# A change to a kernel

A Trainium2 kernel in raw Bass for eight cores. Each change is traced through the code before it is run; then its result is given, and at the end why.

## The inputs

From the reference program:

~~~python
D_MODEL = 1024
BATCH = 2
SEQ = 8192
DEPTH = 1
HEAD_DIM = 64
GRID_W = 64
NA_HEADS = 8
NA_KH_MAX = 8
NA_KW = 16
NA_QCB = NA_KW
NA_SPAN = 2 * NA_KW
SW_HEADS = 8
SW_KV_HEADS = 2
SW_WINDOW = 128
SW_BLOCK = 128
T5_BUCKETS = 32
T5_MAX_DIST = 128
FFN_HIDDEN = -(-8 * D_MODEL // (3 * 256)) * 256
A_W = NA_HEADS * HEAD_DIM
B_QW = SW_HEADS * HEAD_DIM
B_KVW = SW_KV_HEADS * HEAD_DIM
IN_WIDTHS = [A_W, A_W, A_W, B_QW, B_KVW, B_KVW, D_MODEL, D_MODEL]
IN_WIDTH = sum(IN_WIDTHS)
IN_SPLITS = list(np.cumsum(IN_WIDTHS)[:-1])
RMS_EPS = 1e-6
NEG_INF = -1e30
def setup_inputs(seed: int = 0) -> dict:
    key = jax.random.key(seed)
    ks = jax.random.split(key, 18)
    f32 = jnp.float32
    def w(k, shape, fan_in):
        return jax.random.normal(k, shape, f32) * fan_in ** -0.5
    def gain(k, shape):
        return 1.0 + 0.05 * jax.random.normal(k, shape, f32)
    return {
        "x": jax.random.normal(ks[0], (BATCH, SEQ, D_MODEL), f32),
        "norm_mix": gain(ks[1], (DEPTH, D_MODEL)),
        "w_in": w(ks[2], (DEPTH, D_MODEL, IN_WIDTH), D_MODEL),
        "q_norm_a": gain(ks[3], (DEPTH, HEAD_DIM)),
        "k_norm_a": gain(ks[4], (DEPTH, HEAD_DIM)),
        "rpb_a": 0.1 * jax.random.normal(ks[5], (DEPTH, 2 * NA_KH_MAX - 1, 2 * NA_KW - 1, NA_HEADS), f32),
        "q_norm_b": gain(ks[6], (DEPTH, HEAD_DIM)),
        "k_norm_b": gain(ks[7], (DEPTH, HEAD_DIM)),
        "sink_b": 1.0 + 0.5 * jax.random.normal(ks[8], (DEPTH, SW_HEADS), f32),
        "t5_table": 0.1 * jax.random.normal(ks[9], (T5_BUCKETS, SW_HEADS), f32),
        "w_branch_a": w(ks[10], (DEPTH, A_W, D_MODEL), A_W),
        "w_branch_b": w(ks[11], (DEPTH, B_QW, D_MODEL), B_QW),
        "w_out": w(ks[12], (DEPTH, D_MODEL, D_MODEL), D_MODEL),
        "norm_ffn": gain(ks[13], (DEPTH, D_MODEL)),
        "w_gate": w(ks[14], (DEPTH, D_MODEL, FFN_HIDDEN), D_MODEL),
        "w_up": w(ks[15], (DEPTH, D_MODEL, FFN_HIDDEN), D_MODEL),
        "w_down": w(ks[16], (DEPTH, FFN_HIDDEN, D_MODEL), FFN_HIDDEN),
    }
~~~

## The kernel

This version passes the check below. Parts that the changes do not touch are left out, as marked.

~~~python
import numpy as np
import concourse.bass as bass
import concourse.mybir as mybir
from concourse.bass_utils import run_bass_kernel_spmd
F32 = mybir.dt.float32
BF16 = mybir.dt.bfloat16
AF = mybir.ActivationFunctionType
ALU = mybir.AluOpType
AX = mybir.AxisListType
NCORES = 8
D = 1024
T = 8192
TOK = 2048
NT = 16
NE = 20
FF = 2816
NFC = 22
NEG = -30000.0
EPS = 1e-6
HS = 4 * 20 * 16
MYBASE = 17920
SB_TOP = 229376
TOTAL = SB_TOP - MYBASE
_TILE_ORDER = np.arange(128).reshape(2, 8, 8).transpose(1, 0, 2).reshape(128)
def _t5_bucket(rel):
    half = 16
    max_exact = 8
    ret = (rel > 0).astype(np.int32) * half
    n = np.abs(rel)
    large = max_exact + (np.log(np.maximum(n, 1) / max_exact)
                         / np.log(128 / max_exact) * (half - max_exact)).astype(np.int32)
    large = np.minimum(large, half - 1)
    return ret + np.where(n < max_exact, n, large)
# ... lines 34 to 57 left out
def _build_tabB(t5):
    out = np.full((3, 128, 8, 128), NEG, dtype=np.float32)
    k = _TILE_ORDER[:, None]
    q = _TILE_ORDER[None, :]
    for jb in range(3):
        rel = (jb - 1) * 128 + k - q
        ok = np.abs(rel) <= 128
        vals = t5[_t5_bucket(rel), :]
        vals = np.where(ok[:, :, None], vals, np.float32(NEG))
        out[jb] = np.transpose(vals, (0, 2, 1))
    return np.ascontiguousarray(np.transpose(out, (1, 0, 2, 3)).reshape(128, 3 * 1024))
def build_program():
    nc = bass.Bass("TRN2", target_bir_lowering=False)
    PE, DVE, ACT, POOL, SP = nc.tensor, nc.vector, nc.scalar, nc.gpsimd, nc.sync
    def din(name, shape, dt=F32):
        return nc.dram_tensor(name, list(shape), dt, kind="ExternalInput").ap()
    xe = din("xe", [NE * 128, D])
    w_grp = {"vA": din("w_va", [128, 4096]), "kA": din("w_ka", [128, 4096]), "qA": din("w_qa", [128, 4096]),
             "qB": din("w_qb", [128, 4096]), "kvB": din("w_kvb", [128, 2048])}
    gmix = din("gmix", [1, D])
    gffn = din("gffn", [1, D])
# ... lines 79 to 86 left out
    out = nc.dram_tensor("out", [TOK, D], F32, kind="ExternalOutput").ap()
    gts = nc.dram_tensor("gts", [4, 8, 128, 1024], BF16).ap()
    vscr = nc.dram_tensor("vscr", [10, 8, 2, 16, 520], BF16).ap()
    def at(name, shape, dt, rel):
        nbytes = int(np.prod(shape[1:])) * (4 if dt == F32 else 2)
        assert rel % 32 == 0, (name, rel)
        assert rel + nbytes <= TOTAL, (name, rel, nbytes, TOTAL)
        return nc.alloc_sbuf_tensor_at(name, list(shape), dt, offset=MYBASE + rel)
    QAT = at("QAT", [128, NT, 4, 128], BF16, 0)
    QBT = at("QBT", [128, NT, 4, 128], BF16, 16384)
    hT = at("hT", [128, 8, TOK], BF16, 32768)
    KBT = at("KBT", [128, 18 * 128], BF16, 65536)
    VB = at("VB", [128, 18, 2, 65], BF16, 70144)
    tabBsb = at("tabBsb", [128, 3, 1024], BF16, 74848)
    ZA = 80992
    tabAsb = at("tabAsb", [128, 6 * HS], BF16, ZA)
    KAT = at("KAT", [128, 4, NE * 128], BF16, ZA + 15360)
    Z1 = ZA + 35840
    CB = TOTAL - 5216
    gvec = at("gvec", [128, D], F32, CB)
    ident = at("ident", [128, 128], BF16, CB + 4096)
    SM = CB + 4096 + 256
# ... lines 109 to 120 left out
    assert SM + 832 <= TOTAL
    Wsb = {"vA": at("WvA", [128, 8, 512], BF16, Z1), "kA": at("WkA", [128, 8, 512], BF16, Z1 + 8192),
           "kvB": at("WkvB", [128, 8, 256], BF16, Z1 + 16384)}
    xt = [at("xt%d" % i, [128, D], F32, 4096 * i) for i in range(8)]
    grow = at("grow", [1, D], F32, Z1 + 20480)
    onesrow = at("onesrow", [1, 128], F32, Z1 + 24576)
    hTh = at("hTh", [128, 8, 512], BF16, Z1 + 36864)
    hb = [at("hb%d" % i, [128, D], BF16, Z1 + 25600 + 2048 * i) for i in range(4)]
    NV = 5
    vst = [at("vst%d" % i, [128, 8, 65], BF16, Z1 + (51200 + 1056 * i if i < 3 else 33792 + 1056 * (i - 3)))
           for i in range(NV)]
    ZQ = Z1 + 54368
    Wsb["qA"] = at("WqA", [128, 8, 512], BF16, ZQ)
    Wsb["qB"] = at("WqB", [128, 8, 512], BF16, ZQ + 8192)
    ZS = ZQ + 16384
    sq = [at("sq%d" % i, [128, 16, 65], F32, ZS + 4160 * i) for i in range(2)]
    qn = [at("qn%d" % i, [128, 1024], BF16, ZS + 8320 + 2048 * i) for i in range(3)]
    qq = [at("qq%d" % i, [128, 1024], BF16, Z1 + 12288 + 2048 * i) for i in range(4)]
    TAIL = ZS + 16384
# ... lines 140 to 143 left out
    VA = [at("VA%d" % i, [128, 10, 520], BF16, Z1 + 10400 * i) for i in range(2)]
    PT = [at("PT%d" % i, [128, 4, 320], BF16, Z1 + 20800 + 2560 * i) for i in range(6)]
    PR = [at("PR%d" % i, [128, 768], BF16, Z1 + 36160 + 1536 * i) for i in range(3)]
    ot = [at("ot%d" % i, [128, 256], BF16, Z1 + 40768 + 512 * i) for i in range(2)]
    ZG = Z1 + 42080
# ... lines 149 to 153 left out
    WY = [at("WY%d" % i, [128, 8, 128], BF16, wy_at[i]) for i in range(8)]
    ZB = ZA
# ... lines 156 to 158 left out
    ZO = ZB + 18432
    Wout = at("Wout", [128, 8, D], BF16, ZO)
    ZX = ZO + 16384
    xt2 = [at("xt2_%d" % i, [128, D], F32, ZX + 4096 * i) for i in range(4)]
    ZL = ZX + 16384
    gl = [at("gl%d" % i, [128, 1024], BF16, ZL + 2048 * i) for i in range(6)]
    ZF = ZL + 12288
# ... lines 166 to 173 left out
    WGU = [at("WGU%d" % j, [128, 2, 8, 128], BF16, gu_at[j]) for j in range(NFC)]
# ... lines 175 to 181 left out
    WD = [at("WD%d" % j, [128, D], BF16, d_at[j]) for j in range(NFC)]
    ps = nc.alloc_psum_tensor("ps", [128, 4096], F32)
    def bank(k, n=1):
        return ps[:, 512 * k:512 * (k + n)]
    def bankbf(k, n=1):
        return ps[:, 512 * k:512 * (k + n)].bitcast(BF16)
    def sem(name):
        return nc.alloc_semaphore(name)
    s_setp, s_ident, s_ones = sem("setp"), sem("ident"), sem("ones")
    s_xld = [sem("xld%d" % i) for i in range(8)]
    s_gv, s_cst, s_gbc = sem("gv"), sem("cst"), sem("gbc")
# ... lines 193 to 196 left out
    s_xtr, s_hT = sem("xtr"), sem("hT")
    s_vmm, s_vev, s_vone, s_scale = sem("vmm"), sem("vev"), sem("vone"), sem("scale")
    s_vst = [sem("vst%d" % i) for i in range(NV)]
    s_proj, s_vb, s_sq, s_red = sem("proj"), sem("vb"), sem("sq"), sem("red")
    s_rstd, s_qn, s_ttr, s_turn = sem("rstd"), sem("qn"), sem("ttr"), sem("turn")
    s_tab, s_zero = sem("tab"), sem("zero")
# ... lines 203 to 205 left out
    s_recA, s_nA, s_otA, s_oA = sem("recA"), sem("nA"), sem("otA"), sem("oA")
    s_wg = [sem("wg%d" % i) for i in range(4)]
    s_gmm, s_tanh, s_sig = sem("gmm"), sem("tanh"), sem("sig")
    s_gst = [sem("gst%d" % i) for i in range(3)]
    s_sB, s_expB, s_mulB, s_pvB = sem("sB"), sem("expB"), sem("mulB"), sem("pvB")
    s_denB, s_recB, s_nB, s_otB, s_oB = sem("denB"), sem("recB"), sem("nB"), sem("otB"), sem("oB")
    s_xwy = [sem("xwy%d" % i) for i in range(8)]
    s_wout = sem("wout")
    s_gl = [sem("gl%d" % i) for i in range(6)]
    s_xl2 = [sem("xl2_%d" % i) for i in range(4)]
    s_st2 = [sem("st2_%d" % i) for i in range(4)]
    s_ya, s_yb, s_t1, s_t2, s_yadd = sem("ya"), sem("yb"), sem("t1"), sem("t2"), sem("yadd")
    s_xmm, s_res, s_sq2, s_var2, s_rs2 = sem("xmm"), sem("res"), sem("sq2"), sem("var2"), sem("rs2")
    s_h2, s_h2tr, s_h2T = sem("h2"), sem("h2tr"), sem("h2T")
    s_wgu = [sem("wgu%d" % j) for j in range(11)]
    s_wd = [sem("wd%d" % j) for j in range(6)]
    s_gu, s_silu, s_u, s_dmm, s_fin = sem("gu"), sem("silu"), sem("u"), sem("dmm"), sem("fin")
    s_x2l = [sem("x2l%d" % i) for i in range(2)]
    s_ost = [sem("ost%d" % i) for i in range(2)]
    SPAN = [0, 8, 24, 32]
    CBS = (0, 3, 1, 2)
    VAR = [0, 1, 1, 2]
    NA, NB, NGATE = 80, 48, 64
    unitsA = [(hh, cb, kt) for cb in CBS for hh in range(2) for kt in range(10)]
    KAv = KAT[:].rearrange("p a (k b x c) -> p a k b x c", b=8, x=2, c=16)
    NXP = 6
    VONES = (0, 1, 5, 6, 18, 19)
    def hT_of(e):
        if 2 <= e <= 17:
            return hT, (e - 2) * 128
        return hTh, (e if e < 2 else e - 16) * 128
    def width(m):
        return 1024 if m >= NE else 640 if 1 <= m <= 18 else 512
    def proj_bank(m):
        return (2, 0, 6, 4)[(m - NE) % 4] if m >= NE else 4 if m == 19 else 2 * (m % 2)
    def quads(kt):
        return max(kt - 2, 0), min(kt, 7)
    def pv_unit(j):
        return 10 * (j // 4) + 3 + 2 * (j % 4)
    PV_AT = {n: [j for j in range(32) if pv_unit(j) + 2 == n] for n in range(NA + NB)}
    OT_AT = {n: [j for j in range(32) if pv_unit(j) + 4 == n] for n in range(NA + NB)}
    GMM_AT = {n: range(24 + 3 * n, 27 + 3 * n) for n in range(NA)}
    GMM_AT.update({NA + n: range(264 + 248 * n // NB, 264 + 248 * (n + 1) // NB) for n in range(NB)})
    GATE_AT = {n: [m // 8 for m in GMM_AT[n] if m % 8 == 7] for n in range(NA + NB)}
    LEAD = 3
    FRONT = {e: e + LEAD for e in range(13)}
    FRONT.update({14: 16, 16: 17, 18: 18, 19: 19})
    def gate_bank(g):
        return 2 + g if g < 2 else 6 + g % 2
    NG = 8
    STEPS = [("Y", 0, c) for c in range(8)] + [("Y", 1, 0), ("Y", 1, 1)]
    for x in range(22):
        STEPS += [("X", x // 2, x % 2), ("Y", (10 + x) // 8, (10 + x) % 8)]
    STEPS += [("X", 11, 0), ("X", 11, 1)]
    for j in range(NG):
        STEPS += [("G", 0, j), ("X", 12 + j // 2, j % 2)]
    H2_AT = {STEPS.index(("X", t, 1)) + 2: t for t in range(NT)}
    TR_AT = {STEPS.index(("X", t, 1)) + 5: t for t in range(NT)}
    AFTER = {u: ([(0, j) for j in range(NG, NFC)] if u == 0 else [(u, j) for j in range(NFC)]) for u in range(4)}
    def pe_program():
        def x_turn(e):
            if e == 0:
                PE.wait_ge(s_ident, 1)
            PE.wait_ge(s_hs, e + 1)
            if e > 0:
                PE.wait_ge(s_hT, e)
            pT = bankbf(4)
            for c in range(8):
                ins = PE.transpose(out=pT[:, c * 128:(c + 1) * 128], in_=hb[e % 4][:, c * 128:(c + 1) * 128],
                                   identity=ident[:])
            ins.then_inc(s_xtr, 1)
        def project(e, group, pb):
            src, c0 = hT_of(e)
            for c in range(8):
                if e == 0 and group == "vA" and c == 4:
                    PE.wait_ge(s_vA2, 16)
                ins = PE.matmul(pb, lhsT=src[:, c, c0:c0 + 128], rhs=Wsb[group][:, c, :], start=(c == 0), stop=(c == 7))
            return ins
        def v_group(e):
            PE.wait_ge(s_hT, e + 1)
            if e == 0:
                PE.wait_ge(s_w["vA"], 16)
            if e >= 2:
                PE.wait_ge(s_vev, e - 1)
            project(e, "vA", bank(6 + e % 2)).then_inc(s_vmm, 1)
        def k_group(e):
            bk = proj_bank(e)
            if e == 0:
                PE.wait_ge(s_w["kA"], 16)
            if e == 19:
                PE.wait_ge(s_hT, NE)
            elif e >= 2:
                PE.wait_ge(s_qn, e - 1)
            ins = project(e, "kA", bank(bk))
            if width(e) == 640:
                if e == 1:
                    PE.wait_ge(s_w["kvB"], 16)
                ins = project(e, "kvB", bank(bk + 1)[:, 0:256])
            ins.then_inc(s_proj, 1)
        def turn(m):
            pT = bankbf(5)
            PE.wait_ge(s_qn, m + 1)
            if m > 0:
                PE.wait_ge(s_turn, m)
            for c in range(width(m) // 128):
                ins = PE.transpose(out=pT[:, c * 128:(c + 1) * 128], in_=qn[m % 3][:, c * 128:(c + 1) * 128],
                                   identity=ident[:])
            ins.then_inc(s_ttr, 1)
        def q_group(tt):
            bk = proj_bank(NE + tt)
            if tt == 0:
                PE.wait_ge(s_hT, NE)
                PE.wait_ge(s_qn, 18)
                PE.wait_ge(s_w["qA"], 32)
            elif tt == 1:
                PE.wait_ge(s_qn, 19)
            elif tt == 2:
                PE.wait_ge(s_vev, NE)
            elif tt == 3:
                PE.wait_ge(s_qn, 20)
                PE.wait_ge(s_turn, 20)
            else:
                PE.wait_ge(s_qn, NE + tt - 3)
            project(tt + 2, "qA", bank(bk))
            if tt == 0:
                PE.wait_ge(s_w["qB"], 32)
            project(tt + 2, "qB", bank(bk + 1)).then_inc(s_proj, 1)
        def scores_A(n):
            hh, cb, kt = unitsA[n]
            q0, q1 = quads(kt)
            nq = 64 * (q1 - q0 + 1)
            b0 = 2 * (n % 2)
            if n == 0:
                PE.wait_ge(s_qn, 34)
            elif n == 1:
                PE.wait_ge(s_tanh, 2)
            else:
                PE.wait_ge(s_expA, n - 1)
# ... lines 344 to 379 left out
        def turn_A(j):
            pT = bankbf(4 + j % 2)[:, 528:784]
            PE.wait_ge(s_nA, j + 1)
            for c in range(2):
                ins = PE.transpose(out=pT[:, c * 128:(c + 1) * 128], in_=ot[j % 2][:, c * 128:(c + 1) * 128],
                                   identity=ident[:])
            ins.then_inc(s_otA, 1)
# ... lines 387 to 393 left out
                    PE.wait_ge(s_qn, 35 if g >= 2 else 33)
                else:
                    PE.wait_ge(s_tanh, g - 1)
            ins = PE.matmul(bank(gate_bank(g)), lhsT=wgr[q % 4][:, c, :], rhs=hT[:, c, u * 512:(u + 1) * 512],
                            start=(c == 0), stop=(c == 7))
            if c == 7:
                ins.then_inc(s_gmm, 1)
        def gate(g):
            for m in range(8 * g, 8 * g + 8):
                gate_product(m)
        def scores_B(n):
            t, j = n // 3, n % 3
            b0 = 2 * (n % 2)
            if n < 2:
                PE.wait_ge(s_expA, 79 + n)
            else:
                PE.wait_ge(s_expB, n - 1)
            for g in range(2):
                ins = PE.matmul(bank(b0 + g), lhsT=KBT[g * 64:(g + 1) * 64, (t + j) * 128:(t + j + 1) * 128],
                                rhs=QBT[g * 64:(g + 1) * 64, t], start=True, stop=True)
            ins.then_inc(s_sB, 1)
        def values_B(t):
            if t == 0:
                PE.wait_ge(s_oA, 32)
                PE.wait_ge(s_vb, 18)
                PE.wait_ge(s_scale, 3)
            else:
                PE.wait_ge(s_oB, t)
            for j in range(3):
                n = 3 * t + j
                PE.wait_ge(s_mulB, n + 1)
                for h in range(8):
                    g = h // 4
                    ins = PE.matmul(bank(4 + g)[:, 65 * (h % 4):65 * (h % 4) + 65],
                                    lhsT=PTb[n % 6][:, h * 128:(h + 1) * 128], rhs=VB[:, t + j, g, :],
                                    start=(j == 0 and h % 4 == 0), stop=(j == 2 and h % 4 == 3))
            ins.then_inc(s_pvB, 1)
        def turn_B(t):
            PE.wait_ge(s_nB, t + 1)
            for r in range(4):
                pT = bankbf(4 + r // 2)[:, 528 + (r % 2) * 128:528 + (r % 2) * 128 + 128]
                ins = PE.transpose(out=pT, in_=otb[t % 2][:, r * 128:(r + 1) * 128], identity=ident[:])
            ins.then_inc(s_otB, 1)
        def branch(u, c):
            k = 8 * u + c
            if c == 0:
                PE.wait_ge(s_oB, 4 * u + 4)
            if u == 0:
                PE.wait_ge(s_xwy[c], 32 if c < NXP else 16)
            if k < 2:
                PE.wait_ge(s_expB, 47)
# ... lines 445 to 473 left out
        def h2_turn(t):
            PE.wait_ge(s_h2, t + 1)
            if t < 2:
                PE.wait_ge(s_oB, 16)
            else:
                PE.wait_ge(s_h2T, t - 1)
            pT = bankbf(4 + t % 2)
            for c in range(8):
                ins = PE.transpose(out=pT[:, c * 128:(c + 1) * 128], in_=h2b[t % 2][:, c * 128:(c + 1) * 128],
                                   identity=ident[:])
            ins.then_inc(s_h2tr, 1)
        def gate_up(u, j):
            s, k = j % 2, NFC * u + j
            if k == 0:
                PE.wait_ge(s_t1, 32)
            elif k == 1:
                PE.wait_ge(s_t2, 32)
            else:
                PE.wait_ge(s_u, k - 1)
            if u == 0 and j % 2 == 0:
                PE.wait_ge(s_wgu[j // 2], 32)
            if j == 0:
                PE.wait_ge(s_h2T, 4 * u + 4)
            for half in range(2):
                for c in range(8):
                    ins = PE.matmul(bank(2 * s + half), lhsT=WGU[j][:, half, c, :],
                                    rhs=hT[:, c, u * 512:(u + 1) * 512], start=(c == 0), stop=(c == 7))
            ins.then_inc(s_gu, 1)
        PE.wait_ge(s_setp, 4)
        PE.wait_ge(s_gv, 16)
        for half in range(2):
            ins = PE.matmul(bank(half), lhsT=onesrow[:], rhs=grow[:, half * 512:(half + 1) * 512],
                            start=True, stop=True)
        ins.then_inc(s_gbc, 1)
        x_turn(0)
        for e in range(LEAD):
            x_turn(e + 1)
            v_group(e)
        for e in range(NE):
            if e in FRONT:
                if FRONT[e] + 1 < NE:
                    x_turn(FRONT[e] + 1)
                v_group(FRONT[e])
            if e >= 2:
                turn(e - 2)
            k_group(e)
        for tt in range(NT):
            q_group(tt)
            if tt < 2:
                turn(NE - 2 + tt)
        for g in range(3):
            gate(g)
        for n in range(NA):
            scores_A(n)
# ... lines 528 to 562 left out
                if u == 0 and j == NG + 2:
                    h2_turn(14)
                    h2_turn(15)
            for i in range(4):
                tile = 4 * u + i
                d0 = 4 + 2 * (i % 2)
                if tile == 0:
                    PE.wait_ge(s_h2T, 16)
                elif tile == 1:
                    PE.wait_ge(s_res, 32)
                else:
                    PE.wait_ge(s_fin, tile - 1)
                for c in range(2):
                    for j in range(NFC):
                        if i == 0 and c == 0:
                            PE.wait_ge(s_u, NFC * u + j + 1)
                        if tile == 0 and c == 0 and j % 4 == 0:
                            PE.wait_ge(s_wd[j // 4], 16 * min(4, NFC - j))
                        ins = PE.matmul(bank(d0 + c), lhsT=uT[j][:, i * 128:(i + 1) * 128],
                                        rhs=WD[j][:, c * 512:(c + 1) * 512], start=(j == 0), stop=(j == NFC - 1))
                ins.then_inc(s_dmm, 1)
    def dve_program():
        def h_scale(e):
            DVE.wait_ge(s_rsx, e + 1)
            if e == 0:
                DVE.wait_ge(s_scale, 1)
            DVE.scalar_tensor_tensor(out=hb[e % 4][:], in0=xt[e % 8][:], scalar=rsx[:, e:e + 1], in1=gvec[:],
                                     op0=ALU.mult, op1=ALU.mult).then_inc(s_hs, 1)
        def h_copy(e):
            dst, c0 = hT_of(e)
            DVE.wait_ge(s_xtr, e + 1)
            DVE.tensor_copy(out=dst[:, :, c0:c0 + 128],
                            in_=bankbf(4).rearrange("p (a t) -> p a t", a=8)).then_inc(s_hT, 1)
        def reduce(m):
            nh = width(m) // 64
            DVE.wait_ge(s_sq, m + 1)
            if m >= 3:
                DVE.wait_ge(s_rstd, m - 2)
            DVE.tensor_reduce(out=ssq[m % 3][:, 0:nh], in_=sq[m % 2][:, 0:nh, :], axis=AX.X,
                              op=ALU.add).then_inc(s_red, 1)
        def normalize(m):
            w, nh, s = width(m), width(m) // 64, m % 3
            DVE.wait_ge(s_rstd, m + 1)
            if 3 <= m < NE:
                DVE.wait_ge(s_ttr, m - 2)
            if m == NE:
                DVE.wait_ge(s_proj, NE)
            if m >= NE + 4:
                DVE.wait_ge(s_qT[m % 4], 32 * ((m - NE) // 4))
            DVE.tensor_tensor(
                out=(qq[m % 4] if m >= NE else qn[s])[:, 0:w].rearrange("p (h d) -> p h d", d=64),
                in0=bank(proj_bank(m), 2)[:, 0:w].rearrange("p (h d) -> p h d", d=64),
                in1=rstd[s][:, 0:nh].unsqueeze(2).to_broadcast([128, nh, 64]), op=ALU.mult).then_inc(s_qn, 1)
        def weigh_A(n):
            hh, cb, kt = unitsA[n]
            q0, q1 = quads(kt)
            nq = 64 * (q1 - q0 + 1)
            DVE.wait_ge(s_expA, n + 1)
            if n == 0:
                DVE.wait_ge(s_tab, 7)
            if n >= 6:
                DVE.wait_ge(s_pvA, PT_DONE[n - 6])
            tv = tabAsb[:, (2 * VAR[cb] + hh) * HS:(2 * VAR[cb] + hh + 1) * HS].rearrange("p (h x) -> p h x", h=4)
            pv = PR[n % 3][:, 0:4 * nq].rearrange("p (h x) -> p h x", h=4)
            pos0 = q0 - (kt - 2)
            parts = [(pos0 * 64, pos0 * 64, nq, 0)]
            if kt == 2:
                parts = [(12 * 16, 0, 64, 0), (64, 64, 128, 64)]
            elif kt == 7:
# ... lines 632 to 636 left out
        def divide_A(j):
            i = j % 2
            ov = bank(4 + i)[:, 0:260].rearrange("p (h d) -> p h d", d=65)
            DVE.wait_ge(s_pvA, j + 1)
            DVE.reciprocal(out=rdenA[i][:].unsqueeze(2), in_=ov[:, :, 64:65]).then_inc(s_recA, 1)
            DVE.wait_ge(s_recA, j + 1)
            if j >= 2:
                DVE.wait_ge(s_otA, j - 1)
            DVE.tensor_tensor(out=ot[i][:].rearrange("p (h d) -> p h d", d=64), in0=ov[:, :, 0:64],
                              in1=rdenA[i][:].unsqueeze(2).to_broadcast([128, 4, 64]),
                              op=ALU.mult).then_inc(s_nA, 1)
        def weigh_B(n):
            t, j = n // 3, n % 3
            DVE.wait_ge(s_expB, n + 1)
            if n == 0:
                DVE.wait_ge(s_tab, 10)
            if n >= 6:
                DVE.wait_ge(s_pvB, n // 3 - 1)
            DVE.tensor_tensor(out=PTb[n % 6][:], in0=PRb[n % 2][:], in1=tabBsb[:, j, :],
                              op=ALU.mult).then_inc(s_mulB, 1)
# ... lines 657 to 680 left out
            DVE.tensor_tensor(out=t1s[k % 2][:], in0=bank(k % 2), in1=gl[k % 6][:, 0:512],
                              op=ALU.mult).then_inc(s_t1, 1)
            DVE.wait_ge(s_yb, k + 1)
            DVE.tensor_tensor(out=t2s[k % 2][:], in0=bank(2 + k % 2), in1=gl[k % 6][:, 512:1024],
                              op=ALU.mult).then_inc(s_t2, 1)
        def residual(t, half):
            DVE.wait_ge(s_xmm, 2 * t + half + 1)
            if half == 0:
                DVE.wait_ge(s_xl2[t % 4], 16 * (t // 4 + 1))
            v = xt2[t % 4][:, half * 512:(half + 1) * 512]
            DVE.tensor_tensor(out=v, in0=bank(6 + half), in1=v, op=ALU.add).then_inc(s_res, 1)
        def h2_scale(t):
            DVE.wait_ge(s_rs2, t + 1)
            if t == 0:
                DVE.wait_ge(s_gv, 32)
            if t >= 2:
                DVE.wait_ge(s_h2tr, t - 1)
            DVE.scalar_tensor_tensor(out=h2b[t % 2][:], in0=xt2[t % 4][:], scalar=rs2[:, t:t + 1], in1=gvec[:],
                                     op0=ALU.mult, op1=ALU.mult).then_inc(s_h2, 1)
        def gated(u, j):
            s, k = j % 2, NFC * u + j
            DVE.wait_ge(s_silu, k + 1)
            if j == 0 and u > 0:
                DVE.wait_ge(s_dmm, 4 * u)
            DVE.tensor_tensor(out=uT[j][:], in0=bank(2 * s + 1), in1=sgb[s][:], op=ALU.mult).then_inc(s_u, 1)
        DVE.wait_ge(s_setp, 2)
        DVE.tensor_copy(out=ident[:], in_=identf[:]).then_inc(s_ident, 1)
        DVE.wait_ge(s_gbc, 1)
        DVE.tensor_copy(out=gvec[:], in_=bank(0, 2)).then_inc(s_scale, 1)
        h_scale(0)
        for e in range(LEAD + 1):
            h_copy(e)
            h_scale(e + 1)
        for e in range(NE):
            if e in FRONT:
                if FRONT[e] + 2 < NE:
                    h_scale(FRONT[e] + 2)
                if FRONT[e] + 1 < NE:
                    h_copy(FRONT[e] + 1)
            if e >= 1:
                normalize(e - 1)
            reduce(e)
            if e == 0:
                DVE.wait_ge(s_cst, 16)
                DVE.scalar_tensor_tensor(out=qsA[:], in0=cst[:, 0:1], scalar=8.0, in1=cst[:, 1:2],
                                         op0=ALU.mult, op1=ALU.mult)
                DVE.scalar_tensor_tensor(out=qsB[:], in0=cst[:, 2:3], scalar=8.0, in1=cst[:, 3:4],
                                         op0=ALU.mult, op1=ALU.mult).then_inc(s_scale, 1)
                DVE.tensor_copy(out=VB[:, :, :, 64:65],
                                in_=vms[:, 1:19].unsqueeze(2).unsqueeze(3).to_broadcast([128, 18, 2, 1])
                                ).then_inc(s_scale, 1)
        for tt in range(NT):
            reduce(NE + tt)
# ... lines 734 to 773 left out
                DVE.wait_ge(s_x2l[tile % 2], 16 * (tile // 2 + 1))
                DVE.tensor_tensor(out=x2t[tile % 2][:], in0=bank(4 + 2 * (i % 2), 2), in1=x2t[tile % 2][:],
                                  op=ALU.add).then_inc(s_fin, 1)
    def act_program():
        def x_square(e):
            if e < NXP:
                ACT.wait_ge(s_xwy[e], 16)
            else:
                ACT.wait_ge(s_xld[e % 8], 16 * ((e - NXP) // 8 + 1))
            if e >= 4:
                ACT.wait_ge(s_xtr, e - 3)
            ACT.activation(out=hb[e % 4][:], in_=xt[e % 8][:], func=AF.Square,
                           accum_out=ssqx[:, e:e + 1]).then_inc(s_stat, 1)
        def v_copy(e):
            i = e % NV
            ACT.wait_ge(s_vmm, e + 1)
            if e >= NV:
                ACT.wait_ge(s_vst[i], 16 * (e // NV))
            ACT.activation(out=vst[i][:, :, 0:64], in_=bank(6 + e % 2).rearrange("p (h d) -> p h d", d=64),
                           func=AF.Copy).then_inc(s_vev, 1)
        def square(m):
            w, nh = width(m), width(m) // 64
            ACT.wait_ge(s_proj, m + 1)
            if m == 0:
                ACT.wait_ge(s_ones, 2)
            if width(m) == 640:
                ACT.activation(out=VB[:, m - 1, :, 0:64],
                               in_=bank(proj_bank(m) + 1)[:, 128:256].rearrange("p (h d) -> p h d", d=64),
                               func=AF.Copy).then_inc(s_vb, 1)
            if m >= 2:
                ACT.wait_ge(s_red, m - 1)
            ACT.activation(out=sq[m % 2][:, 0:nh, 0:64],
                           in_=bank(proj_bank(m), 2)[:, 0:w].rearrange("p (h d) -> p h d", d=64),
                           func=AF.Square).then_inc(s_sq, 1)
        def turned(m):
            pT = bankbf(5)
            ACT.wait_ge(s_ttr, m + 1)
            if m == 0:
                ACT.wait_ge(s_scale, 2)
            ins = ACT.activation(out=KAv[:, :, m // 2, :, m % 2, :],
                                 in_=pT[:, 0:512].rearrange("p (a b c) -> p a b c", b=8, c=16),
                                 func=AF.Copy, scale=qsA[:, 0:1])
            if width(m) == 640:
                ins = ACT.activation(out=KBT[:, (m - 1) * 128:m * 128], in_=pT[:, 512:640],
                                     func=AF.Copy, scale=qsB[:, 0:1])
            ins.then_inc(s_turn, 1)
        def exp_A(n):
            q0, q1 = quads(unitsA[n][2])
            nq = 64 * (q1 - q0 + 1)
            ACT.wait_ge(s_sA, n + 1)
            if n >= 3:
                ACT.wait_ge(s_mulA, n - 2)
            ACT.activation(out=PR[n % 3][:, 0:4 * nq].rearrange("p (b x) -> p b x", b=2),
                           in_=bank(2 * (n % 2), 2).rearrange("p (b x) -> p b x", b=2)[:, :, 0:2 * nq],
                           func=AF.Exp).then_inc(s_expA, 1)
        def out_A(j):
            hh, cb, kt = unitsA[pv_unit(j)]
            m = j % 4
            ACT.wait_ge(s_otA, j + 1)
            ACT.activation(out=QAT[:, 4 * m:4 * m + 4, 2 * hh:2 * hh + 2, 32 * cb:32 * cb + 32].rearrange("p t a x -> p a t x"),
                           in_=bankbf(4 + j % 2)[:, 528:784].rearrange("p (a t x) -> p a t x", a=2, x=32),
                           func=AF.Copy).then_inc(s_oA, 1)
        def gate_tanh(g):
            ACT.wait_ge(s_gmm, g + 1)
            if g >= 3:
                ACT.wait_ge(s_sig, g - 2)
            ACT.activation(out=th[g % 3][:], in_=bank(gate_bank(g)), func=AF.Tanh, scale=0.5).then_inc(s_tanh, 1)
        def exp_B(n):
            b0 = 2 * (n % 2)
            ACT.wait_ge(s_sB, n + 1)
            if n >= 2:
                ACT.wait_ge(s_mulB, n - 1)
            ACT.activation(out=PRb[n % 2][:], in_=bank(b0, 2), func=AF.Exp).then_inc(s_expB, 1)
        def out_B(t):
            ACT.wait_ge(s_otB, t + 1)
            ACT.activation(
                out=QBT[:, t].rearrange("p (b i) q -> p b i q", b=2),
                in_=bankbf(4, 2).rearrange("p (b x) -> p b x", b=2)[:, :, 528:784].rearrange(
                    "p b (i q) -> p b i q", i=2),
                func=AF.Copy).then_inc(s_oB, 1)
        def x2_square(t):
            ACT.wait_ge(s_res, 2 * t + 2)
            if t == 0:
                ACT.wait_ge(s_pvB, 16)
            if t >= 2:
                ACT.wait_ge(s_h2tr, t - 1)
            ACT.activation(out=h2b[t % 2][:], in_=xt2[t % 4][:], func=AF.Square,
                           accum_out=ssq2[:, t:t + 1]).then_inc(s_sq2, 1)
        def h2_copy(t):
            ACT.wait_ge(s_h2tr, t + 1)
            ACT.activation(out=hT[:, :, t * 128:(t + 1) * 128],
                           in_=bankbf(4 + t % 2).rearrange("p (a t) -> p a t", a=8), func=AF.Copy).then_inc(s_h2T, 1)
        def table_step(k):
            if k == 0:
                ACT.wait_ge(s_cst, 16)
                ACT.activation(out=sinkexp[:], in_=cst[:, 4:12], func=AF.Exp).then_inc(s_tab, 1)
            elif k < 7:
                if k == 1:
                    ACT.wait_ge(s_tabA, 16)
                v = tabAsb[:, (k - 1) * HS:k * HS]
                ACT.activation(out=v, in_=v, func=AF.Exp).then_inc(s_tab, 1)
            else:
                if k == 7:
                    ACT.wait_ge(s_tabB, 16)
                v = tabBsb[:, k - 7, :]
                ACT.activation(out=v, in_=v, func=AF.Exp).then_inc(s_tab, 1)
        def silu(u, j):
            s, k = j % 2, NFC * u + j
            ACT.wait_ge(s_gu, k + 1)
            if k >= 2:
                ACT.wait_ge(s_u, k - 1)
            ACT.activation(out=sgb[s][:], in_=bank(2 * s), func=AF.Silu).then_inc(s_silu, 1)
        for e in range(4):
            x_square(e)
        for e in range(LEAD):
            v_copy(e)
            x_square(e + 4)
        for e in range(NE):
            if e in FRONT:
                v_copy(FRONT[e])
            if e >= 2:
                turned(e - 2)
            if e in FRONT and FRONT[e] + 4 < NE:
                x_square(FRONT[e] + 4)
            square(e)
        for tt in range(NT):
# ... lines 900 to 940 left out
    def pool_program():
        def load_w(k, part=0, parts=1):
            n = 8 // parts
            src = w_grp[k].rearrange("p (c n) -> p c n", c=8)
            POOL.dma_start(out=Wsb[k][:, part * n:(part + 1) * n, :], in_=src[:, part * n:(part + 1) * n, :]
                           ).then_inc(s_vA2 if k == "vA" and part == 1 else s_w[k], 16)
        def load_x(e):
            POOL.dma_start(out=xt[e][:], in_=xe[e * 128:(e + 1) * 128, :]).then_inc(s_xwy[e], 16)
        def x_rstd(e):
            POOL.wait_ge(s_stat, e + 1)
            POOL.tensor_scalar(out=rsx[:, e:e + 1], in0=ssqx[:, e:e + 1], scalar1=1.0 / D, scalar2=EPS,
                               op0=ALU.mult, op1=ALU.add).then_inc(s_var, 1)
            POOL.wait_ge(s_var, e + 1)
            POOL.tensor_tensor(out=rsx[:, e:e + 1], in0=rsx[:, e:e + 1], in1=mhalf[:, 0:1],
                               op=ALU.pow).then_inc(s_rsx, 1)
        def v_ones(e):
            if e >= NV:
                POOL.wait_ge(s_vst[e % NV], 16 * (e // NV))
            if e == 0:
                POOL.wait_ge(s_cst, 16)
                POOL.wait_ge(s_ones, 2 + NV)
            POOL.tensor_copy(out=vst[e % NV][:, :, 64:65],
                             in_=vms[:, e:e + 1].unsqueeze(1).to_broadcast([128, 8, 1])).then_inc(s_vone, 1)
        def rsqrt(m):
            nh, s = width(m) // 64, m % 3
            POOL.wait_ge(s_red, m + 1)
            if m >= 3:
                POOL.wait_ge(s_qn, m - 2)
            POOL.tensor_tensor(out=rstd[s][:, 0:nh], in0=ssq[s][:, 0:nh], in1=mhalf[:, 0:nh],
                               op=ALU.pow).then_inc(s_rstd, 1)
        def load_wg(q):
            if q >= 4:
                POOL.wait_ge(s_gmm, 4 * (q - 3))
            POOL.dma_start(out=wgr[q % 4][:].rearrange("p c n -> p (c n)"), in_=w_gt[q]).then_inc(s_wg[q % 4], 16)
        def gate_sig(g):
            q, u = g // 4, g % 4
            if u == 0 and q + 3 < 16:
                load_wg(q + 3)
            POOL.wait_ge(s_tanh, g + 1)
            if g >= 3:
                POOL.wait_ge(s_gst[g % 3], 16 * (g // 3))
            POOL.tensor_scalar(out=sg[g % 3][:], in0=th[g % 3][:], scalar1=0.5, scalar2=0.5,
                               op0=ALU.mult, op1=ALU.add).then_inc(s_sig, 1)
        def load_wy(k):
            POOL.dma_start(out=WY[k][:].rearrange("p c n -> p (c n)"), in_=w_y[k]).then_inc(s_xwy[k], 16)
        def load_gu(j):
            POOL.dma_start(out=WGU[j][:].rearrange("p a c n -> p (a c n)"), in_=w_gu[j]).then_inc(s_wgu[j // 2], 16)
        def load_wd(j):
            POOL.dma_start(out=WD[j][:], in_=w_dn[j]).then_inc(s_wd[j // 4], 16)
        def y_add(k):
            POOL.wait_ge(s_t2, k + 1)
            if k % 8 == 0 and k >= 16:
                POOL.wait_ge(s_xmm, k - 8)
            POOL.tensor_tensor(out=yT[(k // 8) % 2][:, k % 8, :], in0=t1s[k % 2][:], in1=t2s[k % 2][:],
                               op=ALU.add).then_inc(s_yadd, 1)
        def x2_rstd(t):
            POOL.wait_ge(s_sq2, t + 1)
            POOL.tensor_scalar(out=rs2[:, t:t + 1], in0=ssq2[:, t:t + 1], scalar1=1.0 / D, scalar2=EPS,
                               op0=ALU.mult, op1=ALU.add).then_inc(s_var2, 1)
            POOL.wait_ge(s_var2, t + 1)
            POOL.tensor_tensor(out=rs2[:, t:t + 1], in0=rs2[:, t:t + 1], in1=mhalf[:, 0:1],
                               op=ALU.pow).then_inc(s_rs2, 1)
        load_x(0)
        load_w("vA", 0, 2)
        load_w("vA", 1, 2)
        POOL.memset(onesrow[:], 1.0)
        POOL.memset(identf[:], 0.0).then_inc(s_setp, 1)
        POOL.wait_ge(s_setp, 1)
        POOL.affine_select(out=identf[:], in_=identf[:], pattern=[[-1, 128]], compare_op=ALU.not_equal, fill=1.0,
                           base=0, channel_multiplier=1).then_inc(s_setp, 1)
        POOL.memset(mhalf[:], -0.5).then_inc(s_setp, 2)
        load_x(1)
        load_x(2)
        load_w("kA")
        for i in range(2):
            POOL.memset(sq[i][:, :, 64:65], 64.0 * EPS).then_inc(s_ones, 1)
        for i in range(NV):
            POOL.memset(vst[i][:, :, 64:65], 1.0).then_inc(s_ones, 1)
        POOL.wait_ge(s_setp, 4)
        x_rstd(0)
        load_x(3)
        load_w("kvB")
        x_rstd(1)
        load_x(4)
        load_x(5)
        x_rstd(2)
        x_rstd(3)
        for e in range(LEAD):
            if e in VONES:
                v_ones(e)
            x_rstd(e + 4)
        for e in range(NE):
            if e in FRONT:
                if FRONT[e] + 4 < NE:
                    x_rstd(FRONT[e] + 4)
                if FRONT[e] in VONES:
                    v_ones(FRONT[e])
            rsqrt(e)
            if 2 <= e < 10 and e % 2 == 0:
                load_w("qA" if e < 6 else "qB", (e // 2 - 1) % 2, 2)
            if e == 12:
                POOL.dma_start(out=tabAsb[:], in_=tabA).then_inc(s_tabA, 16)
                POOL.dma_start(out=tabBsb[:].rearrange("p a b -> p (a b)"), in_=tabB).then_inc(s_tabB, 16)
        POOL.wait_ge(s_proj, NE)
        for i in range(NV):
            POOL.wait_ge(s_vst[i], 16 * len(range(i, NE, NV)))
        for q in range(3):
            load_wg(q)
        for tt in range(NT):
            rsqrt(NE + tt)
        for g in range(3):
# ... lines 1052 to 1102 left out
    def sp_program():
        def x_load(e):
            SP.wait_ge(s_hs, e - 4)
            SP.dma_start(out=xt[e % 8][:], in_=xe[e * 128:(e + 1) * 128, :]).then_inc(s_xld[e % 8], 16)
        def v_store(e):
            SP.wait_ge(s_vev, e + 1)
            if e in VONES:
                SP.wait_ge(s_vone, VONES.index(e) + 1)
            SP.dma_start(out=vscr[e // 2, :, e % 2],
                         in_=vst[e % NV][:].rearrange("p h d -> p (h d)")).then_inc(s_vst[e % NV], 16)
        def q_transpose(tt):
            SP.wait_ge(s_qn, NE + tt + 1)
            for i, dst in enumerate((QAT, QBT)):
                SP.dma_start(out=dst[:, tt], in_=qq[tt % 4][:, 512 * i:512 * i + 512],
                             transpose=True).then_inc(s_qT[tt % 4], 16)
        def va_load(k):
            c0 = 4 * SPAN[CBS[k]]
            if k >= 2:
                SP.wait_ge(s_pvA, 8 * (k - 1))
            SP.dma_start(
                out=VA[k % 2][:], in_=vscr.rearrange("k b h c x -> k (b h c) x")[:, c0:c0 + 128].rearrange(
                    "k n x -> n k x")).then_inc(s_va[k % 2], 16)
        def gate_store(g):
            q, u = g // 4, g % 4
            SP.wait_ge(s_sig, g + 1)
            SP.dma_start(out=gts[u, q // 2][:, (q % 2) * 512:(q % 2) * 512 + 512],
                         in_=sg[g % 3][:]).then_inc(s_gst[g % 3], 16)
        def gate_load(k):
            u, c = k // 8, k % 8
            if k >= 6:
                SP.wait_ge(s_t2, k - 5)
            for g in (8 * c + u, 8 * c + 4 + u):
                SP.wait_ge(s_gst[g % 3], 16 * (g // 3 + 1))
            SP.dma_start(out=gl[k % 6][:], in_=gts[u, c]).then_inc(s_gl[k % 6], 16)
        def x2_load(t):
            if t >= 4:
                SP.wait_ge(s_st2[t % 4], 16 * (t // 4))
                SP.wait_ge(s_h2, t - 3)
            SP.dma_start(out=xt2[t % 4][:], in_=xe[(t + 2) * 128:(t + 3) * 128, :]).then_inc(s_xl2[t % 4], 16)
        def x2_store(t):
            SP.wait_ge(s_res, 2 * t + 2)
            SP.dma_start(out=out[t * 128:(t + 1) * 128, :], in_=xt2[t % 4][:]).then_inc(s_st2[t % 4], 16)
        def x2t_load(tile):
            if tile < 2:
                SP.wait_ge(s_st2[tile], 64)
                SP.wait_ge(s_h2, 16)
            else:
                SP.wait_ge(s_ost[tile % 2], 16 * (tile // 2))
            SP.dma_start(out=x2t[tile % 2][:], in_=out[tile * 128:(tile + 1) * 128, :]).then_inc(s_x2l[tile % 2], 16)
        SP.dma_start(out=grow[:], in_=gmix).then_inc(s_gv, 16)
        SP.dma_start(out=cst[:], in_=consts).then_inc(s_cst, 16)
        x_load(6)
        x_load(7)
        for e in range(LEAD):
            v_store(e)
            x_load(e + 8)
        for e in range(NE):
            if e in FRONT:
                v_store(FRONT[e])
                if FRONT[e] + 8 < NE:
                    x_load(FRONT[e] + 8)
        SP.wait_ge(s_proj, NE)
        for i in range(NV):
            SP.wait_ge(s_vst[i], 16 * len(range(i, NE, NV)))
        va_load(0)
        SP.wait_ge(s_hs, NE)
        for tt in range(NT):
            q_transpose(tt)
        for g in range(3):
            gate_store(g)
        for i in range(4):
            SP.wait_ge(s_qT[i], 128)
        va_load(1)
        for n in range(NA):
            for g in GATE_AT[n]:
                gate_store(g)
            if n == 23:
# ... lines 1180 to 1210 left out
    PT_DONE = [max(j for j in range(32) if pv_unit(j) // 10 == n // 10 and pv_unit(j) - 3 <= n <= pv_unit(j)) + 1
# ... lines 1212 to 1218 left out
_CACHE = {}
def _host_inputs(x, norm_mix, w_in, q_norm_a, k_norm_a, rpb_a, q_norm_b, k_norm_b, sink_b, t5_table,
# ... lines 1221 to 1224 left out
    def cols(a, b):
        return f(wi[:, :, a:b].transpose(1, 0, 2)).reshape(128, -1)
# ... lines 1227 to 1246 left out
    for c in range(NCORES):
# ... lines 1248 to 1250 left out
        for i, a in enumerate((q_norm_a, k_norm_a, q_norm_b, k_norm_b)):
            consts[:, i] = np.tile(f(a[0]).reshape(64), 2)
# ... lines 1253 to 1279 left out
~~~

## The check

Each version is built for the chip and then run in the instruction-level simulator with its race detector on. The run must end, and the outputs must be finite and agree with the reference within bounds. A version can fail by a data race, a semaphore race, a deadlock, NaN or inf, wrong values, a read of memory that it has not written, or a refusal by the build. The simulator fills memory that was never written with NaN and refuses most reads of bytes that still belong to an earlier tile.

## Change 1, to the kernel above

~~~diff
--- before.py
+++ after.py
@@ -228,7 +228,7 @@
     NA, NB, NGATE = 80, 48, 64
     unitsA = [(hh, cb, kt) for cb in CBS for hh in range(2) for kt in range(10)]
     KAv = KAT[:].rearrange("p a (k b x c) -> p a k b x c", b=8, x=2, c=16)
-    NXP = 6
+    NXP = 7
     VONES = (0, 1, 5, 6, 18, 19)
     def hT_of(e):
         if 2 <= e <= 17:
@@ -247,9 +247,9 @@
     GMM_AT = {n: range(24 + 3 * n, 27 + 3 * n) for n in range(NA)}
     GMM_AT.update({NA + n: range(264 + 248 * n // NB, 264 + 248 * (n + 1) // NB) for n in range(NB)})
     GATE_AT = {n: [m // 8 for m in GMM_AT[n] if m % 8 == 7] for n in range(NA + NB)}
-    LEAD = 3
-    FRONT = {e: e + LEAD for e in range(13)}
-    FRONT.update({14: 16, 16: 17, 18: 18, 19: 19})
+    LEAD = 5
+    FRONT = {e: e + LEAD for e in range(10)}
+    FRONT.update({11: 15, 13: 16, 15: 17, 17: 18, 19: 19})
     def gate_bank(g):
         return 2 + g if g < 2 else 6 + g % 2
     NG = 8
@@ -296,6 +296,8 @@
                 PE.wait_ge(s_hT, NE)
             elif e >= 2:
                 PE.wait_ge(s_qn, e - 1)
+                if e >= 3:
+                    PE.wait_ge(s_vb, e - 2)
             ins = project(e, "kA", bank(bk))
             if width(e) == 640:
                 if e == 1:
@@ -315,6 +317,7 @@
             bk = proj_bank(NE + tt)
             if tt == 0:
                 PE.wait_ge(s_hT, NE)
+                PE.wait_ge(s_vb, 18)
                 PE.wait_ge(s_qn, 18)
                 PE.wait_ge(s_w["qA"], 32)
             elif tt == 1:
@@ -416,7 +419,7 @@
             if t == 0:
                 PE.wait_ge(s_oA, 32)
                 PE.wait_ge(s_vb, 18)
-                PE.wait_ge(s_scale, 3)
+                PE.wait_ge(s_scale, 4)
             else:
                 PE.wait_ge(s_oB, t)
             for j in range(3):
@@ -499,7 +502,7 @@
                     ins = PE.matmul(bank(2 * s + half), lhsT=WGU[j][:, half, c, :],
                                     rhs=hT[:, c, u * 512:(u + 1) * 512], start=(c == 0), stop=(c == 7))
             ins.then_inc(s_gu, 1)
-        PE.wait_ge(s_setp, 4)
+        PE.wait_ge(s_scale, 1)
         PE.wait_ge(s_gv, 16)
         for half in range(2):
             ins = PE.matmul(bank(half), lhsT=onesrow[:], rhs=grow[:, half * 512:(half + 1) * 512],
@@ -585,7 +588,7 @@
         def h_scale(e):
             DVE.wait_ge(s_rsx, e + 1)
             if e == 0:
-                DVE.wait_ge(s_scale, 1)
+                DVE.wait_ge(s_scale, 2)
             DVE.scalar_tensor_tensor(out=hb[e % 4][:], in0=xt[e % 8][:], scalar=rsx[:, e:e + 1], in1=gvec[:],
                                      op0=ALU.mult, op1=ALU.mult).then_inc(s_hs, 1)
         def h_copy(e):
@@ -703,6 +706,7 @@
             if j == 0 and u > 0:
                 DVE.wait_ge(s_dmm, 4 * u)
             DVE.tensor_tensor(out=uT[j][:], in0=bank(2 * s + 1), in1=sgb[s][:], op=ALU.mult).then_inc(s_u, 1)
+        DVE.memset(onesrow[:], 1.0).then_inc(s_scale, 1)
         DVE.wait_ge(s_setp, 2)
         DVE.tensor_copy(out=ident[:], in_=identf[:]).then_inc(s_ident, 1)
         DVE.wait_ge(s_gbc, 1)
@@ -796,20 +800,20 @@
             ACT.wait_ge(s_proj, m + 1)
             if m == 0:
                 ACT.wait_ge(s_ones, 2)
-            if width(m) == 640:
-                ACT.activation(out=VB[:, m - 1, :, 0:64],
-                               in_=bank(proj_bank(m) + 1)[:, 128:256].rearrange("p (h d) -> p h d", d=64),
-                               func=AF.Copy).then_inc(s_vb, 1)
             if m >= 2:
                 ACT.wait_ge(s_red, m - 1)
             ACT.activation(out=sq[m % 2][:, 0:nh, 0:64],
                            in_=bank(proj_bank(m), 2)[:, 0:w].rearrange("p (h d) -> p h d", d=64),
                            func=AF.Square).then_inc(s_sq, 1)
+            if width(m) == 640:
+                ACT.activation(out=VB[:, m - 1, :, 0:64],
+                               in_=bank(proj_bank(m) + 1)[:, 128:256].rearrange("p (h d) -> p h d", d=64),
+                               func=AF.Copy).then_inc(s_vb, 1)
         def turned(m):
             pT = bankbf(5)
             ACT.wait_ge(s_ttr, m + 1)
             if m == 0:
-                ACT.wait_ge(s_scale, 2)
+                ACT.wait_ge(s_scale, 3)
             ins = ACT.activation(out=KAv[:, :, m // 2, :, m % 2, :],
                                  in_=pT[:, 0:512].rearrange("p (a b c) -> p a b c", b=8, c=16),
                                  func=AF.Copy, scale=qsA[:, 0:1])
@@ -1003,26 +1007,25 @@
         load_x(0)
         load_w("vA", 0, 2)
         load_w("vA", 1, 2)
-        POOL.memset(onesrow[:], 1.0)
         POOL.memset(identf[:], 0.0).then_inc(s_setp, 1)
         POOL.wait_ge(s_setp, 1)
         POOL.affine_select(out=identf[:], in_=identf[:], pattern=[[-1, 128]], compare_op=ALU.not_equal, fill=1.0,
                            base=0, channel_multiplier=1).then_inc(s_setp, 1)
         POOL.memset(mhalf[:], -0.5).then_inc(s_setp, 2)
-        load_x(1)
-        load_x(2)
-        load_w("kA")
+        for e in range(1, 4):
+            load_x(e)
         for i in range(2):
             POOL.memset(sq[i][:, :, 64:65], 64.0 * EPS).then_inc(s_ones, 1)
         for i in range(NV):
             POOL.memset(vst[i][:, :, 64:65], 1.0).then_inc(s_ones, 1)
         POOL.wait_ge(s_setp, 4)
         x_rstd(0)
-        load_x(3)
-        load_w("kvB")
-        x_rstd(1)
         load_x(4)
         load_x(5)
+        x_rstd(1)
+        load_w("kA")
+        load_x(6)
+        load_w("kvB")
         x_rstd(2)
         x_rstd(3)
         for e in range(LEAD):
@@ -1151,7 +1154,6 @@
             SP.dma_start(out=x2t[tile % 2][:], in_=out[tile * 128:(tile + 1) * 128, :]).then_inc(s_x2l[tile % 2], 16)
         SP.dma_start(out=grow[:], in_=gmix).then_inc(s_gv, 16)
         SP.dma_start(out=cst[:], in_=consts).then_inc(s_cst, 16)
-        x_load(6)
         x_load(7)
         for e in range(LEAD):
             v_store(e)
~~~

### Trace

1. The hunks in order.
 - `NXP` 6→7: affects `s_xwy`, `s_xld`, `xt[6]`.
 - `LEAD` 3→5 and a new `FRONT`: affects the `hb`, `vst`, `xt` rings and banks 4, 6, 7.
 - `k_group`: adds `s_vb >= e-2` for e = 3 to 18.
 - `q_group(0)`: adds `s_vb >= 18`.
 - `values_B`: `s_scale` 3→4.
 - PE start: `s_setp >= 4` becomes `s_scale >= 1`.
 - `h_scale`: `s_scale` 1→2.
 - DVE: a new `memset(onesrow)` with an increment of `s_scale`.
 - `square`: the VB copy moves behind the Square. `turned`: `s_scale` 2→3.
 - Pool: the `onesrow` memset goes, and loads are reordered with `load_x(6)` added.
 - SP: `x_load(6)` goes.

2. `NXP`. Pool now loads xt[0..6], one each on `s_xwy[0..6]`; SP loads 7 to 19. `x_square(7)` waits `s_xld[7] >= 16`, from `x_load(7)`. For e=14, (14-7)//8+1 = 1 on slot 6, its first SP load. For e=15 the value is 2 on slot 7, after loads 7 and 15. For e=19 it is 2 on slot 3, after loads 11 and 19. `branch` waits `32 if c < NXP`; slot 6 now gets 16 from x and 16 from `load_wy(6)`. The counts agree.

3. `FRONT`. Keys 0..9 give 5..14, then 11:15, 13:16, 15:17, 17:18, 19:19. With the prologue's 0..4, every tile 0..19 has one `v_group`, `v_copy` and `v_store`. `x_turn` runs 0..5 in the prologue, then FRONT+1 = 6..19. `h_scale` runs 0..6, then FRONT+2 = 7..19. `h_copy` runs 0..5, then 6..19. `x_square` and `x_rstd` run 0..8, then 9..19. SP loads run 7, 8..12, then 13..19. Nothing is missed or doubled.

4. Does the longer lead deadlock in the prologue? PE runs `x_turn(0)`, then `x_turn(e+1)`, `v_group(e)`. `x_turn(5)` needs hs 6, hence rsx 6, hence `x_square(5)`, which follows `v_copy(1)` on ACT; `v_group(1)` was issued earlier. DVE's last prologue `h_scale(6)` needs `x_square(6)`, behind `v_copy(2)` and xtr 3, both available. SP's `x_load(12)` waits hs 8, from `h_scale(7)` in DVE iteration 0, which needs rsx 8 and stat 8. `x_square(7)` needs only `x_load(7)` (hs 3), `v_copy(3)` and xtr 4. No cycle appears.

5. Main loop, e=0: PE does `x_turn(6)` (hs 7, hT 6), `v_group(5)` (vev 4), `k_group(0)`. ACT does `v_copy(5)` after `s_vst[0] >= 16`, from store 0. Pool does `x_rstd(9)`, `v_ones(5)`, `rsqrt(0)`. `x_square(9)` needs xtr 6 and `x_load(9)` (hs 5), both past. Middle, e=5, F=10: `x_square(14)` needs xtr 11 from PE iteration 4, and `x_load(14)`, issued in SP iteration 1 behind hs 10 from DVE iteration 2. Sparse end, e=11, F=15: `x_square(19)` needs xtr 16, from `x_turn(15)` at e=9; `x_load(19)` is in SP iteration 6 behind hs 15. Last, e=19: `v_group(19)` needs hT 20, whose `h_copy(19)` is in DVE iteration 17. `k_group(18)` reads tile 18, ready since `v_group(18)` at e=17. The loop progresses.

6. Ring overwrites. `x_square(e)` writes `hb[e%4]` after xtr e-3, when tile e-4 is transposed. `x_load(e)` waits hs e-4, beyond the e-7 its slot needs. `v_ones` keeps the order 0,1,5,6,18,19, matching `VONES.index(e) + 1`; `v_ones(19)` waits `s_vst[4] >= 48`, after store 14. These close.

7. `onesrow` and `s_scale`. The new order on DVE is memset 1, gvec 2, qsB 3, VB ones 4. PE waits 1 before the broadcast matmul; `h_scale(0)` waits 2; `turned(0)` 3; `values_B(0)` 4. Every printed wait names the same event as before. All increments come from DVE, whose queue the Trainium skill calls strict FIFO. The lost `s_setp >= 4` on PE covered `onesrow` and Pool's constants; `x_turn(0)` waits `s_ident`, which follows `s_setp >= 2`, and `mhalf` is read by Pool after its own wait. The memset is fp32 on one SBUF partition, legal for DVE.

8. Reordered loads: `k_group(0)` waits `s_w["kA"]`, `k_group(1)` waits `s_w["kvB"]`. `x_rstd(1)` ahead of them needs only `x_square(1)`, whose load is already issued. `s_ones >= 2` still follows both `sq` memsets.

9. The VB copy. `s_sq` now fires before the copy, so `s_qn` no longer covers it. Can PE overwrite bank bk+1 first? `k_group(3)` reuses banks 2,3 of m=1 and waits `s_vb >= 1`; `k_group(18)` waits 16, for m=16. `k_group(2)` follows m=0, which has no VB part; `k_group(19)` uses bank 4. `q_group(0)` waits 18, covering m=17 and, by PE order, m=18 for `q_group(1)`. ACT reaches `square(18)` before any wait on q work. The write hazard closes.

10. Can `normalize(m)` on DVE meet the copy? For m=1 it reads bank 3 columns 0:128; ACT reads columns 128:256 of bank 3. The chain s_sq, s_red, s_rstd does not include `s_vb`, so these two reads are unordered. The Trainium skill's PSUM page says even read against read in one bank and quadrant can collide. Both are reads on disjoint bytes, so no value can change by order alone. In time, the copy directly follows Square on ACT, while normalize must first pass a DVE reduce over 640 elements and a Pool pow. Overlap is unlikely but not excluded by a semaphore.

11. Left out lines (`branch`, `scores_A`, the end of the programs) are not judged. No cycle, miscount or unordered write was found. The one open place is step 10: a detector that counts unordered same-bank reads would report a bank conflict there. The riskiest rewritten access, PE's reuse of bank bk+1, is closed by `PE.wait_ge(s_vb, e - 2)`. The forecast is a pass, with a bank conflict as the main alternative.

Verdict before the run: it passes the check (chance of passing: 62 in 100).

### Result

The version failed with a data race.

~~~text
PsumBankConflict: PSUM bank conflict (core 0): DVE READ(ps) and the earlier Activation READ(ps) both use PSUM bank 3, partitions 0-31, and nothing orders them: the earlier instruction is Activation instruction #21 and engine DVE is only synchronized with Activation instructions through #20.
Prior Instruction I-8495 : ACT Activation out=[dt.bfloat16@VB_47_set:[[2340, 128], [65, 2], [1, 64]]] in=[dt.float32@ps_set+1664:[[4096, 128], [1, 128]], 0, 1, 0] func=ActivationFunctionType.Copy  update:S[vb]++1
Current Instruction I-6983 : DVE TensorTensor out=[dt.bfloat16@qn1_93_set:[[1024, 128], [1, 640]]] in=[dt.float32@ps_set+1024:[[4096, 128], [1, 640]], dt.float32@rstd1_103_set:[[16, 128], [1, 10], [0, 64]]] op=AluOpType.mult  update:S[qn]++1
~~~

## Trying a fix

Step 10 found it: Activation instruction #21 is the VB copy of m=1 (I-8495, ps+1664, bank 3), and I-6983 is `normalize(1)` reading ps+1024 for 640 columns. DVE knows Activation only through #20, the Square, because `s_rstd` descends from `s_sq`. `normalize` therefore needs `s_vb >= m` whenever the width is 640.

~~~diff
--- before.py
+++ after.py
@@ -607,4 +607,6 @@
             w, nh, s = width(m), width(m) // 64, m % 3
             DVE.wait_ge(s_rstd, m + 1)
+            if w == 640:
+                DVE.wait_ge(s_vb, m)
             if 3 <= m < NE:
                 DVE.wait_ge(s_ttr, m - 2)
~~~

The copies of m = 1 to 18 raise `s_vb` to exactly m, so each `normalize(m)` starts after its own copy, and Square stays first. ACT issues that copy right after the Square, with no wait between them, so no cycle arises. The `s_vb` waits on PE become redundant but stay true. What remains is a second fault hidden behind the first, in the longer lead or the left-out lines; none shows in the printed code, so a pass is likely. Chance of passing: 88 in 100.

The patched version passed the check.

The pass confirms that ordering DVE behind the `VB` copy removes the reported conflict and that no second fault shows; the patched version was not run on a chip. The patch cures the fault. It gives up only the overlap of `normalize(m)` with its own copy and keeps the Square first. "redundant" holds for bank reuse, but `q_group(0)`'s `PE.wait_ge(s_vb, 18)` still asks for one copy more than `s_qn` 18 implies.

## Why change 1 failed

The deciding rule is in the Trainium skill's PSUM page: two engines on one bank and quadrant must be kept apart in time, ScalarE and VectorE reads on disjoint columns included. Before the change, the copy stood ahead of the Square on ACT, so the Square's `s_sq` increment released the bank after both reads.

That page measured an error status and wrong read data. A chip is harmed only if the accesses overlap in time. The copy follows the Square at once, while DVE first awaits a reduce and a Pool pow, so overlap looks unlikely; not run.

The trace in hindsight. Step 10 found the exact pair and the exact gap, then discounted it: "Both are reads on disjoint bytes, so no value can change by order alone." That sets aside the rule the same step had just cited, which turns on overlap in time and not on shared bytes. Colliding readers can get wrong data.

The step also weighed likely timing, although the check runs with a race detector that asks only whether something orders the pair. The patched version adds exactly that order, and it passed.

Step 11 named the open place and what a detector would report there, yet it forecast a pass and ranked the conflict as an alternative. Step 9 covered the PE overwrite correctly.

A small figure is off: step 10's reduce covers 10 × 65 = 650 elements, not 640, because `sq` carries the epsilon column.

To carry over. When a PSUM access is moved behind the instruction whose increment released the bank, check every other engine that waits on that increment, directly or through other semaphores, and touches the same bank and quadrant, readers on disjoint columns included.
